# A change to a kernel

A Trainium2 kernel in Tile for eight cores. Each change is traced through the code before it is run; then its result is given, and at the end why.

## The inputs

From the reference program:

~~~python
D_MODEL = 1024
BATCH = 1
SEQ = 512
DEPTH = 2
GRID_W = 64
CTX_LEN = 256
N_MIXERS = 2
N_A_LAYERS = (DEPTH + N_MIXERS - 1) // N_MIXERS
N_B_LAYERS = DEPTH // N_MIXERS
DN_ALPHA = (2.0 * DEPTH) ** 0.25
DN_BETA = (8.0 * DEPTH) ** -0.25
LN_EPS = 1e-5
CHUNK = 128
ROWS_PER_CHUNK = CHUNK // GRID_W
A_WIDTH = D_MODEL
A_HEADS = 8
A_GROUP = A_WIDTH // A_HEADS
GLA_HEADS = 4
GLA_DK = D_MODEL // 2 // GLA_HEADS
GLA_DV = D_MODEL // GLA_HEADS
GLA_QK = GLA_HEADS * GLA_DK
GLA_V = GLA_HEADS * GLA_DV
GLA_GATE_RANK = 16
GLA_TAU = 16.0
GLA_CHUNK = 64
GLA_IN = 2 * GLA_QK + 2 * GLA_V + 2 * GLA_GATE_RANK
PEER_HEADS = 8
PEER_NKEYS = 128
PEER_EXPERTS = PEER_NKEYS * PEER_NKEYS
PEER_QDIM = 128
PEER_HALF = PEER_QDIM // 2
PEER_TOPK = 16
PEER_BLOCK = 128
kernel_name = "hybrid_chunkmlp_gla_peer_prefix_dit"
_drawn_inputs = setup_float32
def setup_float32(seed: int = 0) -> dict:
    key = jax.random.key(0)
    ks = jax.random.split(key, 24)
    f32 = jnp.float32
    def nrm(k, shape, s):
        return jax.random.normal(k, shape, f32) * s
    d = D_MODEL
    return {
        "x": nrm(ks[0], (BATCH, SEQ, d), 1.0),
        "c": nrm(ks[1], (BATCH, d), 1.0),
        "ctx": nrm(ks[2], (BATCH, CTX_LEN, d), 1.0),
        "c_ctx": nrm(ks[3], (d,), 1.0),
        "w_mod": nrm(ks[4], (DEPTH, d, 6 * d), 0.5 * d ** -0.5),
        "b_mod": nrm(ks[5], (DEPTH, 6 * d), 0.01),
        "ln_g": 1.0 + nrm(ks[6], (DEPTH, 2, d), 0.01),
        "ln_b": nrm(ks[7], (DEPTH, 2, d), 0.01),
        "a_w_in": nrm(ks[8], (N_A_LAYERS, d, 2 * A_WIDTH), d ** -0.5),
        "a_norm_g": 1.0 + nrm(ks[9], (N_A_LAYERS, A_WIDTH), 0.01),
        "a_norm_b": nrm(ks[10], (N_A_LAYERS, A_WIDTH), 0.01),
        "a_w_s": nrm(ks[11], (N_A_LAYERS, A_HEADS, CHUNK, CHUNK), CHUNK ** -0.5),
        "a_b_s": 1.0 + nrm(ks[12], (N_A_LAYERS, A_HEADS, CHUNK), 0.01),
        "a_w_out": nrm(ks[13], (N_A_LAYERS, A_WIDTH, d), DN_BETA * A_WIDTH ** -0.5),
        "b_w_in": nrm(ks[14], (N_B_LAYERS, d, GLA_IN), d ** -0.5),
        "b_w_gate": nrm(ks[15], (N_B_LAYERS, 2, GLA_GATE_RANK, GLA_QK), GLA_GATE_RANK ** -0.5),
        "b_gate_bias": nrm(ks[16], (N_B_LAYERS, 2, GLA_QK), 0.01),
        "b_gn_g": 1.0 + nrm(ks[17], (N_B_LAYERS, GLA_V), 0.01),
        "b_w_out": nrm(ks[18], (N_B_LAYERS, GLA_V, d), DN_BETA * GLA_V ** -0.5),
        "p_w_q": nrm(ks[19], (DEPTH, d, PEER_HEADS * PEER_QDIM), d ** -0.5),
        "p_keys": nrm(ks[20], (DEPTH, 2, PEER_NKEYS, PEER_HALF), PEER_HALF ** -0.5),
        "p_u": nrm(ks[21], (DEPTH, PEER_EXPERTS, d), d ** -0.5),
        "p_v": nrm(ks[22], (DEPTH, PEER_EXPERTS, d), DN_BETA),
    }
def setup_float32(seed=0):
    import zlib
    import numpy as np
    out = dict(_drawn_inputs(seed))
    spreads = {}
    factors = {'ctx': 6.189,
     'c_ctx': 8.0,
     'b_mod': 4.544,
     'a_norm_g': 37.309,
     'a_norm_b': 40.541,
     'a_b_s': 42.475,
     'b_w_gate': 3.952,
     'b_gate_bias': 8.0,
     'b_gn_g': 64.0}
    for name, (base, spread) in spreads.items():
        noise = np.random.default_rng([zlib.crc32(name.encode()), seed]).standard_normal(out[name].shape)
        drawn = base * np.exp(spread * noise) if base else spread * noise
        out[name] = __import__('jax').numpy.asarray(drawn.astype(out[name].dtype))
    for name, factor in factors.items():
        out[name] = (out[name] * factor).astype(out[name].dtype)
    return out
def setup_inputs():
    return {k: jnp.asarray(v).astype(jnp.bfloat16) for k, v in setup_float32(0).items()}
~~~

## The kernel

This version passes the check below. Parts that the changes do not touch are left out, as marked.

~~~python
import math
from concourse import mybir, bass
AF = mybir.ActivationFunctionType
OP = mybir.AluOpType
BF = mybir.dt.bfloat16
F32 = mybir.dt.float32
I32 = mybir.dt.int32
U16 = mybir.dt.uint16
GROUPS = [list(range(8))]
ALPHA = 4.0 ** 0.25
EPS = 1e-5
ALL8 = ("core_a", "core_b", "hbm")
# ... lines 13 to 26 left out
class K:
    def __init__(self, tc, ins, outs):
        self.tc, self.nc, self.ins, self.out = tc, tc.nc, ins, outs[0]
    def xchg(self, out, in_, stream=None, **kw):
        with self.tc.collective(replica_groups=GROUPS, shared_outs=[out], sems=1, stream=stream) as cc:
            (recv,) = cc.sems
            inc = cc.remote_dma_broadcast_einops(out, in_, remote_sem=recv, **kw)
            cc.wait_inc(recv, inc, acquire=[out])
    def xreduce(self, out, in_, pattern, stream=None):
        with self.tc.collective(replica_groups=GROUPS, shared_outs=[out], shared_ins=[in_], sems=1, stream=stream) as cc:
            (recv,) = cc.sems
            inc = cc.remote_dma_broadcast_einops(out, in_, remote_sem=recv, reduce=pattern, op=OP.add)
            cc.wait_inc(recv, inc, acquire=[out], acquire_for_writing=[in_])
    def big(self, dt=F32, n=1024):
# ... lines 41 to 78 stand in the diff
        nc.vector.tensor_copy(self.sel[:, 1:2], par[:])
        nc.vector.tensor_scalar(self.sel[:, 0:1], self.sel[:, 1:2], -1.0, 1.0, OP.mult, OP.add)
        nc.vector.memset(self.sel[32:33, 1:2], 1.0)
        self.selb = cp.tile([33, 96], F32, name="selb")
        nc.vector.tensor_copy(self.selb[:, 0:64], self.sel[:, 0:1].to_broadcast([33, 64]))
        nc.vector.tensor_copy(self.selb[:, 64:96], self.sel[:, 1:2].to_broadcast([33, 32]))
    def vectors(self):
        nc, cp, ins = self.nc, self.cp, self.ins
        rows = cp.tile([72, 128], BF, name="vrows")
        nc.vector.memset(rows[:], 0.0)
        nc.scalar.dma_start(out=rows[64:65, :], in_=ins["c"][:, :])
        nc.scalar.dma_start(out=rows[65:66, :], in_=ins["c_ctx"][:].unsqueeze(0))
        nc.scalar.dma_start(out=rows[0:32, :], in_=ins["ln_g"][:, :, :].rearrange("l j (k p) -> (l j k) p", p=128))
        nc.scalar.dma_start(out=rows[32:64, :], in_=ins["ln_b"][:, :, :].rearrange("l j (k p) -> (l j k) p", p=128))
        nc.scalar.dma_start(out=rows[66:67, :], in_=ins["a_norm_g"][:, :])
        nc.scalar.dma_start(out=rows[67:68, :], in_=ins["a_norm_b"][:, :])
        nc.sync.dma_start(out=rows[68:70, :], in_=ins["b_gate_bias"][0, :, bass.ds(self.head * 128, 128)])
        nc.scalar.dma_start(out=rows[70:71, :], in_=ins["b_gn_g"][:, :])
        ps = self.sm(BF)
        nc.tensor.transpose(ps[:, 0:72], rows[:], self.idb[0:72, 0:72])
        self.vc = cp.tile([128, 72], F32, name="vc")
        nc.vector.tensor_copy(self.vc[:], ps[:, 0:72])
        self.lng = lambda l, j: self.vc[:, (l * 2 + j) * 8:(l * 2 + j) * 8 + 8]
        self.lnb = lambda l, j: self.vc[:, 32 + (l * 2 + j) * 8:32 + (l * 2 + j) * 8 + 8]
        sc = cp.tile([128, 2], F32, name="sc")
        nc.scalar.activation(sc[:], self.vc[:, 64:66], AF.Silu)
        self.sc4 = cp.tile([128, 4], BF, name="sc4")
        nc.vector.tensor_copy(self.sc4[:, 0:2], sc[:])
        nc.vector.tensor_sub(self.sc4[:, 2:4], sc[:], self.sc4[:, 0:2])
    def mod_piece(self, l, c0, n):
# ... lines 109 to 112 left out
        for j in range(0, n, 512):
            ps = self.sm()
            nc.tensor.matmul(ps[0:4, :], lhsT=self.sc4[:], rhs=wm[:, j:j + 512], start=True, stop=True)
            nc.vector.tensor_copy(pm[:, j:j + 512], ps[0:4, :])
        rv = self.modp.tile([33, 2048], F32, name="rv", tag="rv", bufs=1)
        nc.gpsimd.dma_start(out=rv[32:33, 0:n], in_=self.ins["b_mod"][l:l + 1, c0:c0 + n])
        self.xchg(rv[0:32, 0:n], pm[:, 0:n], repeat="R p f -> S (R p) f")
        return rv
    def mod_cols(self, rv, off, name):
        nc = self.nc
        ps = self.sm()
        for k in range(8):
            nc.tensor.matmul(ps[:, 2 * k:2 * k + 2], lhsT=rv[:, off + k * 128:off + (k + 1) * 128], rhs=self.sel[:],
                             start=True, stop=True)
# ... lines 127 to 135 stand in the diff
                             start=True, stop=True)
            nc.scalar.copy(t[:, j * 512:(j + 1) * 512], ps[0:T, :])
        return t
    def gb(self, l, j, sh, s, name):
        nc = self.nc
        G = self.cp.tile([128, 8, 2], F32, name=name + "G")
        B = self.cp.tile([128, 8, 2], F32, name=name + "B")
        g = self.lng(l, j).unsqueeze(2).to_broadcast([128, 8, 2])
        b = self.lnb(l, j).unsqueeze(2).to_broadcast([128, 8, 2])
        nc.vector.scalar_tensor_tensor(G[:], s[:], 1.0, g, OP.add, OP.mult)
        nc.vector.scalar_tensor_tensor(B[:], s[:], 1.0, b, OP.add, OP.mult)
        nc.vector.tensor_add(B[:], B[:], sh[:])
        return G, B
    def load_ut(self, l):
# ... lines 150 to 156 stand in the diff
                nc.tensor.transpose(ps[:, k * 128:(k + 1) * 128], us[:, k * 128:(k + 1) * 128], self.idb[:])
            eng = nc.scalar.copy if et % 2 else nc.vector.tensor_copy
            eng(UT[:, et].rearrange("p k e -> p (k e)"), ps[:])
        return UT
    def load_keys(self, l):
        nc = self.nc
        kn = self.cp.tile([128, 2, 64], BF, name=f"kn{l}")
        nc.scalar.dma_start(out=kn[:], in_=self.ins["p_keys"][l].rearrange("h k d -> k h d"))
        ps = self.sm(BF)
        nc.tensor.transpose(ps[:, 0:128], kn[:].rearrange("p a b -> p (a b)"), self.idb[:])
        kb = self.cp.tile([128, 256], BF, name=f"kb{l}")
        nc.vector.memset(kb[:], 0.0)
# ... lines 169 to 174 stand in the diff
        for j in range(2):
# ... lines 176 to 185 stand in the diff
    def resid(self, n, l, j, T):
        nc = self.nc
        lr = self.lnp.tile([96, 2, 1024], BF, name="lr")
        nc.scalar.dma_start(out=lr[0:T, 0, :], in_=self.ins["ln_g"][l, j:j + 1, :].partition_broadcast(T))
        nc.scalar.dma_start(out=lr[0:T, 1, :], in_=self.ins["ln_b"][l, j:j + 1, :].partition_broadcast(T))
        x = n
        nc.gpsimd.tensor_mul(x[0:T, :], n[0:T, :], lr[0:T, 0, :])
        nc.gpsimd.tensor_add(x[0:T, :], x[0:T, :], lr[0:T, 1, :])
        return x
    def to_hT(self, n, T, G, B, pool, split):
        nc = self.nc
        ps = self.big()
# ... lines 198 to 200 left out
        h32 = pool.tile([128, 8, T], F32, name="h32", tag="P", bufs=2 if split else 1)
        for hb in range(2):
            src = ps[:, hb * 512:hb * 512 + 4 * T].rearrange("p (k t) -> p k t", t=T)
            ks = slice(hb * 4, hb * 4 + 4)
            for g, (a, b) in enumerate(((0, 64), (64, 96))[:1 if T == 64 else 2]):
                shp = [128, 4, b - a]
                nc.vector.tensor_mul(h32[:, ks, a:b], src[:, :, a:b], G[:, ks, g:g + 1].to_broadcast(shp))
                nc.vector.tensor_add(h32[:, ks, a:b], h32[:, ks, a:b], B[:, ks, g:g + 1].to_broadcast(shp))
        hl = pool.tile([128, 2, 8, T], BF, name="hhl", tag="Ws", bufs=2 if split else 1)
        hi, lo = hl[:, 0], hl[:, 1]
        nc.scalar.copy(hi, h32[:])
        if not split:
            return hi, None
        nc.vector.tensor_sub(lo, h32[:], hi)
        return hi, lo
    def chunk_mlp(self, pool):
        nc, ins = self.nc, self.ins
        rv = self.mod_piece(0, 0, 2048)
        wi = pool.tile([128, 8, 256], BF, name="wi")
        nc.sync.dma_start(out=wi[:, :, 0:128], in_=ins["a_w_in"][0, :, bass.ds(self.pid * 128, 128)].rearrange("(k p) c -> p k c", p=128))
# ... lines 221 to 227 stand in the diff
            for k in range(8):
                nc.tensor.transpose(ps[:, k * 128:(k + 1) * 128], xn[:, k * 128:(k + 1) * 128], self.idb[:])
            eng = nc.scalar.copy if t % 2 else nc.vector.tensor_copy
            eng(xT[:, :, t * 128:(t + 1) * 128], ps[:].rearrange("p (k t) -> p k t", t=128))
        ws = pool.tile([128, 128], BF, name="ws")
        nc.scalar.dma_start(out=ws[:], in_=ins["a_w_s"][0, 0, :, :])
        psw = self.sm(BF)
        nc.tensor.transpose(psw[:, 0:128], ws[:], self.idb[:])
        wsT = pool.tile([128, 128], BF, name="wsT")
        nc.vector.tensor_copy(wsT[:], psw[:, 0:128])
        bsb = pool.tile([128, 128], BF, name="bsb")
        nc.scalar.dma_start(out=bsb[:], in_=ins["a_b_s"][0, 0:1, :].partition_broadcast(128))
        psr = self.sm()
        nc.tensor.matmul(psr[:, 0:128], lhsT=self.ones[:], rhs=wsT[:], start=True, stop=True)
        cst = pool.tile([128, 128], F32, name="cst")
        nc.vector.scalar_tensor_tensor(cst[:], psr[:, 0:128], self.vc[:, 67:68], bsb[:], OP.mult, OP.add)
# ... lines 244 to 250 stand in the diff
        nc.vector.tensor_scalar(s1[:], s[:], 1.0, None, OP.add)
        shs = pool.tile([128, 8, 4], BF, name="shs")
        nc.vector.tensor_copy(shs[:, :, 0:2], sh[:])
        nc.vector.tensor_sub(shs[:, :, 2:4], sh[:], shs[:, :, 0:2])
        wsp = self.tabp.tile([128, 4, 8, 256], BF, name="wq", tag="wq", bufs=1)
        whi = [wsp[:, 0], wsp[:, 1]]
        wlo = [wsp[:, 2], wsp[:, 3]]
        for g in range(2):
            for k in range(8):
                nc.scalar.activation(whi[g][:, k, :], wi[:, k, :], AF.Copy, scale=s1[:, k, g:g + 1])
                nc.vector.scalar_tensor_tensor(wlo[g][:, k, :], wi[:, k, :], s1[:, k, g:g + 1], whi[g][:, k, :], OP.mult, OP.subtract)
        psc = self.sm()
# ... lines 263 to 268 left out
        psv = self.sm()
        for k in range(8):
            nc.tensor.matmul(psv[0:4, 0:128], lhsT=shs[:, k, :], rhs=wi[:, k, 128:256], start=k == 0, stop=k == 7)
        bv = pool.tile([4, 128], F32, name="bv")
        nc.vector.tensor_copy(bv[:], psv[0:4, 0:128])
        vg = pool.tile([128, 6, 128], F32, name="vg")
        stt = pool.tile([128, 6, 6], F32, name="stt")
        for t in range(6):
            g = 0 if t < 4 else 1
            ps = self.sm()
# ... lines 279 to 282 left out
            nc.tensor.matmul(ps[:, 0:128], lhsT=self.sel[0:4, g:g + 1].to_broadcast([4, 128]), rhs=bv[:], start=False, stop=True)
            nc.scalar.activation(vg[:, t, :], ps[:, 0:128], AF.Gelu_apprx_tanh)
            nc.vector.bn_stats(stt[:, t, :], vg[:, t, :])
        str_ = pool.tile([128, 8, 36], F32, name="str")
        self.xchg(str_[:], stt[:].rearrange("p a b -> p (a b)"), repeat="R p f -> S p R f")
        ug = pool.tile([128, 768], F32, name="ug")
        for g, (a, b) in enumerate(((0, 512), (512, 768))):
            ps = self.sm()
            for k in range(8):
                nc.tensor.matmul(ps[:, 0:b - a], lhsT=whi[g][:, k, 0:128], rhs=xT[:, k, a:b], start=k == 0, stop=False)
# ... lines 293 to 305 stand in the diff
        vhi = pool.tile([128, 6, 128], BF, name="vhi")
        vlo = pool.tile([128, 6, 128], BF, name="vlo")
        nc.scalar.copy(vhi[:], vn[:])
        nc.vector.tensor_sub(vlo[:], vn[:], vhi[:])
        us = pool.tile([128, 768], F32, name="us")
        for a, b in ((0, 4), (4, 6)):
            ps = self.sm()
            for t in range(a, b):
                o = ps[:, (t - a) * 128:(t - a + 1) * 128]
# ... lines 315 to 317 left out
            uv = us[:, a * 128:b * 128]
            nc.vector.scalar_tensor_tensor(uv.rearrange("p (t c) -> p t c", c=128), ps[:, 0:n * 128].rearrange("p (t c) -> p t c", c=128),
                                           self.vc[:, 66:67], cst[:].unsqueeze(1).to_broadcast([128, n, 128]), OP.mult, OP.add)
            nc.vector.tensor_mul(uv, uv, ug[:, a * 128:b * 128])
        uss = pool.tile([128, 8, 2, 96], BF, name="uss")
        for o, w, a in ((0, 64, 0), (64, 32, 512)):
            sv = us[:, a:a + 8 * w].rearrange("p (s t) -> p s t", t=w)
            nc.scalar.copy(uss[:, :, 0, o:o + w], sv)
            nc.vector.tensor_sub(uss[:, :, 1, o:o + w], sv, uss[:, :, 0, o:o + w])
        usr = pool.tile([128, 8, 192], BF, name="usr")
        self.xchg(usr[:], uss[:].rearrange("p s h t -> p s (h t)"), rearrange="R p S f -> S p R f")
        wo = self.tabp.tile([128, 8, 1024], BF, name="V", tag="V", bufs=1)
        nc.sync.dma_start(out=wo[:], in_=ins["a_w_out"][0].rearrange("(k p) d -> p k d", p=128))
        ps = self.big()
        for r in range(8):
            for h in range(2):
                for j in range(2):
                    nc.tensor.matmul(ps[0:96, j * 512:(j + 1) * 512], lhsT=usr[:, r, h * 96:(h + 1) * 96],
                                     rhs=wo[:, r, j * 512:(j + 1) * 512], start=r == 0 and h == 0, stop=r == 7 and h == 1)
        y = self.lnp.tile([96, 1024], F32, name="y")
        nc.vector.tensor_mul(y[:], ps[0:96, :], self.g1[0][:])
        nc.vector.scalar_tensor_tensor(y[:], xo[:], ALPHA, y[:], OP.mult, OP.add)
# ... lines 340 to 363 stand in the diff
        he = self.cp.tile([128, 8, 8 * T], BF, name="he", tag="he", bufs=1)
        self.xchg(he[:], hi.rearrange("p k t -> p (k t)"), repeat="R p f -> S p R f")
        xres = self.resid(n, l, 0, T)
        V = self.tabp.tile([128, 16, 1024], BF, name="V", tag="V", bufs=1)
        for q in range(4):
            nc.sync.dma_start(out=V[:, q * 4:(q + 1) * 4, :], in_=ins["p_v"][l, q * 512:(q + 1) * 512, :].rearrange("(e p) d -> p e d", p=128))
        psq = self.big()
        for h in range(8):
            o = psq[:, (h // 4) * 512 + (h % 4) * T:(h // 4) * 512 + (h % 4) * T + T]
            for k in range(8):
                w = self.wq[:, k, h * 128:(h + 1) * 128]
                nc.tensor.matmul(o, lhsT=w, rhs=hi[:, k, :], start=k == 0, stop=False)
                nc.tensor.matmul(o, lhsT=w, rhs=lo[:, k, :], start=False, stop=k == 7)
        qhl = pool.tile([128, 2, 2, 4 * T], BF, name="qhl", tag="P", bufs=2)
        qhi, qlo = qhl[:, 0], qhl[:, 1]
        qv = psq[:].rearrange("p (b f) -> p b f", b=2)[:, :, 0:4 * T]
        nc.scalar.copy(qhi, qv)
        nc.vector.tensor_sub(qlo, qv, qhi)
        sEs = [pool.tile([T, 4, 2, 128], F32, name=f"sE{i}", tag="Wr", bufs=2) for i in range(2)]
        for hp in range(4):
            ps = self.sm()
            for i in range(2):
                h = hp * 2 + i
                sl = slice((h % 4) * T, (h % 4) * T + T)
                o = ps[0:T, i * 256:(i + 1) * 256]
                nc.tensor.matmul(o, lhsT=qhi[:, h // 4, sl], rhs=self.kb[l][:], start=True, stop=False)
                nc.tensor.matmul(o, lhsT=qlo[:, h // 4, sl], rhs=self.kb[l][:], start=False, stop=True)
# ... lines 391 to 411 stand in the diff
                tmp = pool.tile([T, 128], F32, name="tk", tag="tk", bufs=3)
                sv = sEs[h // 4][:, h % 4, p, :]
                nc.vector.max(v1[:, h, p, 0:8], sv)
                nc.vector.match_replace(tmp[:], v1[:, h, p, 0:8], sv, NEG)
                nc.vector.max(v1[:, h, p, 8:16], tmp[:])
        idi = pool.tile([T, 8, 2, 16], I32, name="idi")
        nc.vector.tensor_scalar(idi[:], v1[:].bitcast(I32), 127, None, OP.bitwise_and)
        idx = idi[:].bitcast(F32)
        nc.vector.tensor_scalar(idx[:, :, 0], idi[:, :, 0], float(2 ** 22), float(2 ** 29), OP.mult, OP.add)
        nc.vector.tensor_scalar(idx[:, :, 1], idi[:, :, 1], float(2 ** 15), None, OP.mult)
        cs = pool.tile([T, 8, 50], F32, name="cs")
        ck = pool.tile([T, 8, 50], F32, name="ck")
        for dst, src, eng in ((cs, v1, nc.vector), (ck, idx, nc.gpsimd)):
            off = 0
            for a, na, nb in ((0, 1, 16), (1, 1, 8), (2, 1, 5), (3, 1, 4), (4, 1, 3), (5, 3, 2), (8, 8, 1)):
                if na == 1 or nb == 1:
                    m = max(na, nb)
                    eng.tensor_tensor(dst[:, :, off:off + m], src[:, :, 0, a:a + na].to_broadcast([T, 8, m]) if na == 1 else src[:, :, 0, a:a + na],
                                      src[:, :, 1, 0:nb] if na == 1 else src[:, :, 1, 0:1].to_broadcast([T, 8, m]), OP.add)
                    off += m
                else:
                    for aa in range(a, a + na):
                        eng.tensor_tensor(dst[:, :, off:off + nb], src[:, :, 0, aa:aa + 1].to_broadcast([T, 8, nb]), src[:, :, 1, 0:nb], OP.add)
                        off += nb
        cki = ck[:].bitcast(I32)
# ... lines 437 to 444 left out
        msk = pool.tile([T, 8, 50], F32, name="msk")
        nc.vector.tensor_tensor(msk[:], cs[:], t16[:, :, 15:16].to_broadcast([T, 8, 50]), OP.is_ge)
        e16 = pool.tile([T, 8, 16], F32, name="e16")
        nc.vector.tensor_tensor(e16[:], t16[:], mx.to_broadcast([T, 8, 16]), OP.subtract)
        ec = cs
        nc.vector.tensor_tensor(ec[:], cs[:], mx.to_broadcast([T, 8, 50]), OP.subtract)
# ... lines 451 to 453 left out
        nc.vector.tensor_reduce(Z[:], e16[:], mybir.AxisListType.X, OP.add)
        nc.vector.reciprocal(Z[:], Z[:])
        wb = pool.tile([T, 8, 50], BF, name="wb")
        nc.vector.tensor_tensor(wb[:], ec[:], Z[:].unsqueeze(2).to_broadcast([T, 8, 50]), OP.mult)
        wbi = pool.tile([T, 8, 50], I32, name="wbi")
        nc.vector.tensor_copy(wbi[:], wb[:].bitcast(U16))
        nc.vector.tensor_tensor(cki, cki, wbi[:], OP.bitwise_or)
        pk = ck
        nc.vector.tensor_mul(pk[:], pk[:], msk[:])
        p16 = pool.tile([T, 8, 16], F32, name="p16")
        for h in range(8):
            tmp = pool.tile([T, 50], F32, name="tk3", tag="tk", bufs=3)
            nc.vector.max(p16[:, h, 0:8], pk[:, h, :])
            nc.vector.match_replace(tmp[:], p16[:, h, 0:8], pk[:, h, :], 0.0)
            nc.vector.max(p16[:, h, 8:16], tmp[:])
        p16i = p16[:].bitcast(I32).rearrange("p h k -> p (h k)")
        un = pool.tile([T, 3, 128], I32, name="un")
        nc.vector.tensor_scalar(un[:, 0], p16i, 22, 127, OP.logical_shift_right, OP.bitwise_and)
        nc.vector.tensor_scalar(un[:, 1], p16i, 15, 127, OP.logical_shift_right, OP.bitwise_and)
        nc.vector.tensor_scalar(un[:, 2], p16i, 0x7FFF, None, OP.bitwise_and)
        ub = pool.tile([T, 3, 128], BF, name="ub")
        nc.vector.tensor_copy(ub[:, 0:2], un[:, 0:2])
        nc.vector.tensor_copy(ub[:, 2].bitcast(U16), un[:, 2])
# ... lines 477 to 515 stand in the diff
        return y
    def gla(self, n, pool):
        nc, ins = self.nc, self.ins
        wg = self.wg
        hi, _ = self.to_hT(n, 96, *self.GB1, pool, False)
        he = self.cp.tile([128, 8, 768], BF, name="he", tag="he", bufs=1)
        self.xchg(he[:], hi.rearrange("p k t -> p (k t)"), repeat="R p f -> S p R f")
        xres = self.resid(n, 0, 1, 64)
        wo = self.wob
        nc.sync.dma_start(out=wo, in_=ins["b_w_out"][0].rearrange("(k p) d -> p k d", p=128))
        hv = he[:].rearrange("p r (k t) -> p r k t", k=8)
# ... lines 527 to 532 left out
        for a, b, rhs in ((0, 512, lat), (512, 768, ctx)):
            ps = self.sm()
# ... lines 535 to 537 left out
        for d in range(2):
            for a, b in ((0, 512), (512, 768)):
                ps = self.sm()
                nc.tensor.matmul(ps[:, 0:b - a], lhsT=self.wgate[d * 32:d * 32 + 16, :], rhs=glT[d * 32:d * 32 + 16, a:b], start=True, stop=True)
                nc.scalar.activation(z[:, d, a:b], ps[:, 0:b - a], AF.Identity, bias=self.vc[:, 68 + d:69 + d])
        kf = pool.tile([128, 768], F32, name="kf")
        for a, b, rhs in ((0, 512, lat), (512, 768, ctx)):
            ps = self.sm()
            proj(ps[:, 0:b - a], 128, 128, rhs)
            nc.scalar.copy(kf[:, a:b], ps[:, 0:b - a])
        qf = pool.tile([128, 512], F32, name="qf")
        ps = self.sm()
# ... lines 550 to 554 left out
        nc.scalar.activation(ab[:], ab[:], AF.Ln, bias=1.0)
# ... lines 556 to 558 left out
        for d in range(2):
            nc.vector.tensor_tensor_scan(b[:, d], self.smask[:], g[:, d], 0.0, OP.mult, OP.add)
# ... lines 561 to 566 left out
        for d in range(2):
            nc.vector.tensor_tensor(t1[:, d].rearrange("p (n c) -> p n c", c=64), bend[:, d].unsqueeze(2).to_broadcast([128, 12, 64]), bch[:, d], OP.subtract)
# ... lines 569 to 587 left out
        for a, b_, rhs in ((0, 512, lat), (512, 768, ctx)):
            ps = self.sm()
            proj(ps[:, 0:b_ - a], 128, 256, rhs)
            nc.scalar.copy(vT[:, a:b_], ps[:, 0:b_ - a])
        vt = pool.tile([128, 6, 128], BF, name="vt")
        ps = self.sm(BF)
# ... lines 594 to 597 left out
        for t in range(6):
            ps = self.sm(BF)
# ... lines 600 to 603 left out
        for d in range(2):
            S = pool.tile([128, 128], F32, name=f"S{d}")
            order = [8, 9, 10, 11] + list(range(8)) if d == 0 else [11, 10, 9, 8] + list(range(7, -1, -1))
            for i, c in enumerate(order):
                if c < 8:
                    nc.scalar.copy(Sb[:, d, c], S[:])
                if i == 11:
                    break
                ps = self.sm()
                pr = slice((c % 2) * 64, (c % 2) * 64 + 64)
                nc.tensor.matmul(ps[:, 0:128], lhsT=ket[pr, c // 2, d, :], rhs=vt[pr, c // 2, :], start=True, stop=True)
                if i == 0:
                    nc.vector.tensor_copy(S[:], ps[:, 0:128])
                else:
                    nc.vector.scalar_tensor_tensor(S[:], S[:], dec[:, d, c:c + 1], ps[:, 0:128], OP.mult, OP.add)
        pso = self.big()
        for m in range(4):
            ts = slice(m * 128, (m + 1) * 128)
            ps = self.sm()
            for d in range(2):
                nc.tensor.matmul(ps[:, d * 128:(d + 1) * 128], lhsT=kin[:, d, ts], rhs=qin[:, d, ts], start=True, stop=True)
            at = pool.tile([128, 2, 128], BF, name="at", tag="at", bufs=2)
            nc.vector.tensor_tensor(at[:], ps[:, 0:256].rearrange("p (d c) -> p d c", d=2), self.gmask[:], OP.mult)
# ... lines 627 to 634 left out
        psr = self.sm()
# ... lines 636 to 638 left out
        nc.vector.tensor_scalar(snd[:, :, 1, :], sr[:].rearrange("p (s t) -> p s t", t=64), self.vc[:, 70:71], None, OP.mult)
        nc.vector.tensor_copy(snd[:, :, 0, :], pso[:, 0:512].rearrange("p (s t) -> p s t", t=64))
        rc = pool.tile([128, 8, 2, 64], BF, name="rc")
        self.xchg(rc[:].rearrange("p r a t -> p r (a t)"), snd[:].rearrange("p s a t -> p s (a t)"), rearrange="R p S f -> S p R f")
        ov = rc[:, :, 0, :].rearrange("p (h f) t -> p h f t", f=2)
        rvw = rc[:, :, 1, :].rearrange("p (h f) t -> p h f t", f=2)
        psm = self.sm()
        for f in range(2):
            nc.tensor.matmul(psm[:, 0:256], lhsT=self.inv256[:], rhs=ov[:, :, f, :], start=f == 0, stop=f == 1)
        oc = pool.tile([128, 4, 2, 64], F32, name="E", tag="E", bufs=3)
        mub = psm[:, 0:256].rearrange("p (h t) -> p h t", t=64)
        for f in range(2):
            nc.vector.tensor_tensor(oc[:, :, f, :], ov[:, :, f, :], mub, OP.subtract)
        sq = pool.tile([128, 4, 2, 64], BF, name="sq")
        nc.scalar.activation(sq[:], oc[:], AF.Square)
        psv = self.sm()
# ... lines 655 to 662 stand in the diff
            nc.vector.tensor_tensor(yr[:, :, f, :], oc[:, :, f, :], rvw[:, :, f, :], OP.mult)
        ps = self.big()
        for r in range(8):
            for j in range(2):
                nc.tensor.matmul(ps[0:64, j * 512:(j + 1) * 512], lhsT=yr[:, r // 2, r % 2, :], rhs=wo[:, r, j * 512:(j + 1) * 512],
                                 start=r == 0, stop=r == 7)
        y = self.lnp.tile([96, 1024], F32, name="y")
# ... lines 670 to 676 stand in the diff
        self.wob = vt[:, 0:8, :]
        nc.vector.memset(wg[:, :, 512:576], 0.0)
        w = ins["b_w_in"][0]
        for o, c, n in ((0, self.head * 128, 128), (128, self.head * 128 + 512, 128), (256, self.pid * 128 + 1024, 128),
                        (384, self.pid * 128 + 2048, 128)):
            nc.sync.dma_start(out=wg[:, :, o:o + n], in_=w[:, bass.ds(c, n)].rearrange("(k p) c -> p k c", p=128))
        for d in range(2):
            nc.sync.dma_start(out=wg[:, :, 512 + 32 * d:528 + 32 * d], in_=w[:, 3072 + 16 * d:3088 + 16 * d].rearrange("(k p) c -> p k c", p=128))
# ... lines 685 to 691 stand in the diff
        tc, nc, ins = self.tc, self.nc, self.ins
        self.pid = nc.sync.partition_id()
        self.head = nc.sync.snap(self.pid // 2)
        self.g1, self.g2 = [None, None], [None, None]
# ... lines 696 to 719 stand in the diff
                n = self.ln_core(y, 64)
                lr = self.lnp.tile([96, 2, 1024], BF, name="lr")
                nc.scalar.dma_start(out=lr[0:64, 0, :], in_=ins["ln_g"][1, 1:2, :].partition_broadcast(64))
                nc.scalar.dma_start(out=lr[0:64, 1, :], in_=ins["ln_b"][1, 1:2, :].partition_broadcast(64))
                nc.vector.tensor_mul(n[0:64, :], n[0:64, :], lr[0:64, 0, :])
                fo = pool.tile([64, 1024], BF, name="fo")
                nc.vector.tensor_add(fo[:], n[0:64, :], lr[0:64, 1, :])
                fr = pool.tile([64, 8, 1024], BF, name="G", tag="G")
                self.xchg(fr[:], fo[:], repeat="R p f -> S p R f")
# ... lines 729 to 731 left out
~~~

## The check

Each version is built for the chip and then run in the instruction-level simulator with its race detector on. The run must end, and the outputs must be finite and agree with the reference within bounds. A version can fail by a data race, a semaphore race, a deadlock, NaN or inf, wrong values, a read of memory that it has not written, or a refusal by the build. The simulator fills memory that was never written with NaN and refuses most reads of bytes that still belong to an earlier tile. Tile gives a tile its slot at its first write; tiles of one tag take their slots in the order in which the code first writes them, while other ready work may be reordered; a deadlock over slots is found when the kernel is built. The race detector takes semaphore waits and drains, with what follows from them, as order. Queue order serves between TensorE's matmuls and transposes, except in the row-tile case below; on another engine it does not order a compute instruction's write after an earlier compute instruction's read, whatever the distance. It also counts as data races, when nothing orders them, two engines on one PSUM bank and 32-partition quadrant, reads included; two matmuls from different row tiles of one tiling mode into one bank and quadrant; and two Pool instructions in which different Q7 cores both read or both write the same 16 partitions, the cores being counted from each operand's start partition. A wait on an engine's compute instruction covers its earlier compute instructions. Most reads of SBUF or PSUM bytes last written under another tensor's name are refused, padding included.

## Change 1, to the kernel above

~~~diff
--- before.py
+++ after.py
@@ -41,38 +41,38 @@
         return self.psb.tile([128, n], dt, name="big", tag="big")
     def sm(self, dt=F32):
         return self.pss.tile([128, 512 if dt == F32 else 1024], dt, name="sm", tag="sm")
-    def consts(self):
+    def consts(self, tp):
         nc, cp = self.nc, self.cp
-        ii = cp.tile([128, 128], I32, name="ii")
+        ii = tp.tile([128, 128], I32, name="ii")
         nc.gpsimd.iota(ii[:], [[1, 128]], base=0, channel_multiplier=0)
         pi = cp.tile([128, 1], I32, name="pi")
         nc.gpsimd.iota(pi[:], [[0, 1]], base=0, channel_multiplier=1)
-        iof = cp.tile([128, 128], F32, name="iof")
+        iof = tp.tile([128, 128], F32, name="iof")
         nc.vector.tensor_copy(iof[:], ii[:])
         pf = cp.tile([128, 1], F32, name="pf")
         nc.vector.tensor_copy(pf[:], pi[:])
-        self.iob = cp.tile([128, 128], BF, name="iob")
-        nc.vector.tensor_copy(self.iob[:], ii[:])
         self.idf = cp.tile([128, 128], F32, name="idf")
         nc.vector.tensor_scalar(self.idf[:], iof[:], pf[:], None, OP.is_equal)
         self.idb = cp.tile([128, 128], BF, name="idb")
         nc.vector.tensor_copy(self.idb[:], self.idf[:])
         self.ik = cp.tile([128, 2, 128], I32, name="ik")
         nc.vector.tensor_copy(self.ik[:], ii[:].unsqueeze(1).to_broadcast([128, 2, 128]))
-        jc = cp.tile([128, 1], F32, name="jc")
+        jc = tp.tile([128, 1], F32, name="jc")
         nc.vector.tensor_scalar(jc[:], pf[:], 64.0, None, OP.is_ge)
-        same = cp.tile([128, 128], F32, name="same")
+        same = tp.tile([128, 128], F32, name="same")
         nc.vector.tensor_scalar(same[:], iof[:], 64.0, jc[:], OP.is_ge, OP.is_equal)
         self.gmask = cp.tile([128, 2, 128], F32, name="gmask")
         nc.vector.tensor_scalar(self.gmask[:, 0, :], iof[:], pf[:], None, OP.is_ge)
         nc.vector.tensor_scalar(self.gmask[:, 1, :], iof[:], pf[:], None, OP.is_le)
         nc.vector.tensor_mul(self.gmask[:], self.gmask[:], same[:].unsqueeze(1).to_broadcast([128, 2, 128]))
+        self.io8 = cp.tile([128, 128, 8], BF, name="io8")
+        nc.vector.tensor_copy(self.io8[:], ii[:].unsqueeze(2).to_broadcast([128, 128, 8]))
         self.ones = cp.tile([128, 128], BF, name="ones")
         nc.vector.memset(self.ones[:], 1.0)
         self.inv256 = cp.tile([128, 128], BF, name="inv256")
         nc.vector.memset(self.inv256[:], 1.0 / 256.0)
-        self.mhalf = cp.tile([128, 256], F32, name="mhalf")
-        nc.vector.memset(self.mhalf[:], -0.5)
+        self.epst = cp.tile([128, 1], F32, name="epst")
+        nc.vector.memset(self.epst[:], EPS)
         par = cp.tile([33, 1], I32, name="par")
         nc.vector.tensor_scalar(par[:], pi[0:33, :], 1, None, OP.bitwise_and)
         self.sel = cp.tile([33, 2], F32, name="sel")
@@ -127,9 +127,8 @@
         t = self.cp.tile([128, 8, 2], F32, name=name)
         nc.vector.tensor_copy(t[:], ps[:, 0:16].rearrange("p (k g) -> p k g", g=2))
         return t
-    def mod_row(self, rv, off, T, name, dt):
-        nc = self.nc
-        t = self.cp.tile([T, 1024], dt, name=name)
+    def mod_row(self, rv, off, T, t):
+        nc = self.nc
         for j in range(2):
             ps = self.sm()
             nc.tensor.matmul(ps[0:T, :], lhsT=self.selb[:, 0:T], rhs=rv[:, off + j * 512:off + (j + 1) * 512],
@@ -150,7 +149,7 @@
         nc = self.nc
         UT = self.tabp.tile([128, 16, 8, 128], BF, name="UT", tag="UT", bufs=1)
         for et in range(16):
-            us = self.tabp.tile([128, 1024], BF, name="ust", tag="ust", bufs=3)
+            us = self.tabp.tile([128, 1024], BF, name="ust", tag="ust", bufs=2)
             nc.sync.dma_start(out=us[:], in_=self.ins["p_u"][l, et * 128:(et + 1) * 128, :])
             ps = self.sm(BF)
             for k in range(8):
@@ -169,6 +168,10 @@
         nc.vector.tensor_copy(kb[0:64, 0:128], ps[0:64, 0:128])
         nc.vector.tensor_copy(kb[64:128, 128:256], ps[64:128, 0:128])
         return kb
+    def rstd(self, out, var):
+        nc = self.nc
+        nc.scalar.activation(out, var, AF.Sqrt, bias=self.epst[0:out.shape[0], :])
+        nc.vector.reciprocal(out, out)
     def ln_core(self, y, T):
         nc = self.nc
         st = self.lnp.tile([T, 2, 6], F32, name="st")
@@ -176,10 +179,8 @@
             nc.vector.bn_stats(st[:, j, :], y[0:T, j * 512:(j + 1) * 512])
         mv = self.lnp.tile([T, 2], F32, name="mv")
         nc.vector.bn_aggr(mv[:], st[:].rearrange("p a b -> p (a b)"))
-        ve = self.lnp.tile([T, 1], F32, name="ve")
-        nc.vector.tensor_scalar(ve[:], mv[:, 1:2], EPS, None, OP.add)
         rs = self.lnp.tile([T, 1], F32, name="rs")
-        nc.gpsimd.tensor_tensor(rs[:], ve[:], self.mhalf[0:T, 0:1], OP.pow)
+        self.rstd(rs[:], mv[:, 1:2])
         n = self.lnp.tile([96, 1024], F32, name="n")
         nc.vector.tensor_scalar(n[0:T, :], y[0:T, :], mv[:, 0:1], rs[:], OP.subtract, OP.mult)
         return n
@@ -221,7 +222,7 @@
         nc.sync.dma_start(out=wi[:, :, 128:256], in_=ins["a_w_in"][0, :, bass.ds(self.pid * 128 + 1024, 128)].rearrange("(k p) c -> p k c", p=128))
         xT = self.cp.tile([128, 8, 768], BF, name="he", tag="he", bufs=1)
         for t in range(6):
-            xn = self.tabp.tile([128, 1024], BF, name="ust", tag="ust", bufs=3)
+            xn = self.tabp.tile([128, 1024], BF, name="ust", tag="ust", bufs=2)
             src = ins["x"][0, t * 128:(t + 1) * 128, :] if t < 4 else ins["ctx"][0, (t - 4) * 128:(t - 3) * 128, :]
             nc.scalar.dma_start(out=xn[:], in_=src)
             ps = self.sm(BF)
@@ -244,7 +245,6 @@
         xo = self.lnp.tile([96, 1024], BF, name="xo")
         nc.sync.dma_start(out=xo[0:64, :], in_=ins["x"][0, bass.ds(self.pid * 64, 64), :])
         nc.sync.dma_start(out=xo[64:96, :], in_=ins["ctx"][0, bass.ds(self.pid * 32, 32), :])
-        self.UT = self.load_ut(0)
         sh = self.mod_cols(rv, 0, "sh1c")
         s = self.mod_cols(rv, 1024, "s1c")
         s1 = pool.tile([128, 8, 2], F32, name="s1p")
@@ -293,13 +293,13 @@
                 nc.tensor.matmul(ps[:, 0:b - a], lhsT=wlo[g][:, k, 0:128], rhs=xT[:, k, a:b], start=False, stop=k == 7)
             nc.scalar.activation(ug[:, a:b], ps[:, 0:b - a], AF.Gelu_apprx_tanh, bias=bus[:, g:g + 1])
         self.mods0_rest()
+        self.mods1()
+        self.UT = self.load_ut(0)
         mv = pool.tile([128, 6, 2], F32, name="mv6")
         for t in range(6):
             nc.vector.bn_aggr(mv[:, t, :], str_[:, :, t * 6:(t + 1) * 6])
-        ve = pool.tile([128, 6], F32, name="ve6")
-        nc.vector.tensor_scalar(ve[:], mv[:, :, 1], EPS, None, OP.add)
         rs = pool.tile([128, 6], F32, name="rs6")
-        nc.gpsimd.tensor_tensor(rs[:], ve[:], self.mhalf[:, 0:6], OP.pow)
+        self.rstd(rs[:], mv[:, :, 1])
         vn = pool.tile([128, 6, 128], F32, name="vn")
         for t in range(6):
             nc.vector.tensor_scalar(vn[:, t, :], vg[:, t, :], mv[:, t, 0:1], rs[:, t:t + 1], OP.subtract, OP.mult)
@@ -340,24 +340,24 @@
         return y
     def mods0_rest(self):
         rv = self.mod_piece(0, 2048, 2048)
-        self.g1[0] = self.mod_row(rv, 0, 96, "g1_0", F32)
+        self.g1[0] = self.mod_row(rv, 0, 96, self.cp.tile([96, 1024], F32, name="g1_0"))
         self.sh2 = self.mod_cols(rv, 1024, "sh2c")
         rv = self.mod_piece(0, 4096, 2048)
         self.s2 = self.mod_cols(rv, 0, "s2c")
-        self.g2[0] = self.mod_row(rv, 1024, 96, "g2_0", F32)
+        self.g2[0] = self.mod_row(rv, 1024, 96, self.cp.tile([96, 1024], F32, name="g2_0"))
         self.GB2 = [self.gb(0, 0, self.sh2, self.s2, "m02"), None]
     def mods1(self):
         rv = self.mod_piece(1, 0, 2048)
         sh, s = self.mod_cols(rv, 0, "sh1c1"), self.mod_cols(rv, 1024, "s1c1")
         self.GB1 = self.gb(0, 1, sh, s, "m11")
         rv = self.mod_piece(1, 2048, 2048)
-        self.g1[1] = self.mod_row(rv, 0, 64, "g1_1", BF)
+        self.g1[1] = self.mod_row(rv, 0, 64, self.cp.tile([64, 1024], BF, name="g1_1"))
         sh = self.mod_cols(rv, 1024, "sh2c1")
         rv = self.mod_piece(1, 4096, 2048)
         s = self.mod_cols(rv, 0, "s2c1")
-        self.g2[1] = self.mod_row(rv, 1024, 64, "g2_1", BF)
+        self.g2[1] = self.mod_row(rv, 1024, 64, self.cp.tile([64, 1024], BF, name="g2_1"))
         self.GB2[1] = self.gb(1, 0, sh, s, "m12")
-    def peer(self, l, n, T, pool, mid=None):
+    def peer(self, l, n, T, pool):
         nc, ins = self.nc, self.ins
         NT = 8 * T
         hi, lo = self.to_hT(n, T, *self.GB2[l], pool, True)
@@ -391,21 +391,6 @@
             for i in range(2):
                 nc.vector.scalar_tensor_tensor(sEs[hp // 2][:, (hp % 2) * 2 + i].bitcast(I32), ps[0:T, i * 256:(i + 1) * 256].bitcast(I32).rearrange("p (a b) -> p a b", a=2),
                                                -128, self.ik[0:T], OP.bitwise_and, OP.bitwise_or)
-        G = pool.tile([128, 16, 8, T], BF, name="G")
-        for et in range(16):
-            ps = self.big()
-            for k in range(8):
-                w = self.UT[:, et, k, :]
-                if T == 96:
-                    for hf in range(2):
-                        nc.tensor.matmul(ps[:, hf * 512:hf * 512 + 384], lhsT=w, rhs=he[:, 4 * hf:4 * hf + 4, k * T:(k + 1) * T],
-                                         start=k == 0, stop=k == 7)
-                else:
-                    nc.tensor.matmul(ps[:, 0:512], lhsT=w, rhs=he[:, :, k * T:(k + 1) * T], start=k == 0, stop=k == 7)
-            if T == 96:
-                nc.scalar.activation(G[:, et].rearrange("p (b r) t -> p b (r t)", b=2), ps[:].rearrange("p (b f) -> p b f", b=2)[:, :, 0:384], AF.Gelu_apprx_tanh)
-            else:
-                nc.scalar.activation(G[:, et].rearrange("p r t -> p (r t)"), ps[:, 0:512], AF.Gelu_apprx_tanh)
         v1 = pool.tile([T, 8, 2, 16], F32, name="v1")
         for h in range(8):
             for p in range(2):
@@ -477,39 +462,59 @@
         pst = self.sm(BF)
         for i in range(3):
             nc.tensor.transpose(pst[:, i * 128:i * 128 + T], ub[:, i, :], self.idb[0:T, 0:T])
-        tl = pool.tile([128, 3, T], F32, name="tl")
+        tl = pool.tile([128, 3, T], BF, name="tl")
         nc.vector.tensor_copy(tl[:], pst[:, 0:384].rearrange("p (a b) -> p a b", a=3)[:, :, 0:T])
-        if mid is not None:
-            mid()
+        NG = T // 16
+        wr4 = self.tabp.tile([128, 4, 8, 256], BF, name="wq", tag="wq", bufs=1)
+        Wr = [wr4[:, g] for g in range(4)]
+        for g in range(4, NG):
+            w = pool.tile([128, 8, 256], BF, name="Wr", tag="Wr", bufs=2)
+            Wr.append(w[:])
+        for g in range(NG):
+            Ws = pool.tile([128, 8, 16, 16], BF, name="Ws", tag="Ws", bufs=2)
+            for t8 in range(2):
+                t0 = g * 16 + t8 * 8
+                A = pool.tile([128, 128, 8], BF, name="A", tag="A", bufs=2)
+                B = pool.tile([128, 128, 8], BF, name="B", tag="B", bufs=2)
+                bc = lambda i: tl[:, i, t0:t0 + 8].unsqueeze(1).to_broadcast([128, 128, 8])
+                nc.vector.tensor_tensor(B[:], self.io8[:], bc(1), OP.is_equal)
+                nc.vector.tensor_tensor(A[:], self.io8[:], bc(0), OP.is_equal)
+                nc.vector.tensor_tensor(A[:], A[:], bc(2), OP.mult)
+                for t4 in range(2):
+                    ps = self.sm()
+                    for tt in range(4):
+                        nc.tensor.matmul(ps[:, tt * 128:(tt + 1) * 128], lhsT=B[:, :, t4 * 4 + tt], rhs=A[:, :, t4 * 4 + tt], start=True, stop=True)
+                    q = t8 * 8 + t4 * 4
+                    nc.scalar.copy(Ws[:].rearrange("p s i t -> p (s i) t")[:, :, q:q + 4], ps[:].rearrange("p (t i) -> p i t", t=4))
+            self.xchg(Wr[g], Ws[:].rearrange("p s i t -> p s (i t)"), rearrange="R p S f -> S p R f")
+        G = pool.tile([128, 16, 8, T], BF, name="G")
+        for et in range(16):
+            ps = self.big()
+            for k in range(8):
+                w = self.UT[:, et, k, :]
+                if T == 96:
+                    for hf in range(2):
+                        nc.tensor.matmul(ps[:, hf * 512:hf * 512 + 384], lhsT=w, rhs=he[:, 4 * hf:4 * hf + 4, k * T:(k + 1) * T],
+                                         start=k == 0, stop=k == 7)
+                else:
+                    nc.tensor.matmul(ps[:, 0:512], lhsT=w, rhs=he[:, :, k * T:(k + 1) * T], start=k == 0, stop=k == 7)
+            if T == 96:
+                nc.scalar.activation(G[:, et].rearrange("p (b r) t -> p b (r t)", b=2), ps[:].rearrange("p (b f) -> p b f", b=2)[:, :, 0:384], AF.Gelu_apprx_tanh)
+            else:
+                nc.scalar.activation(G[:, et].rearrange("p r t -> p (r t)"), ps[:, 0:512], AF.Gelu_apprx_tanh)
         red = self.lnp.tile([96, 1024], BF, name="red")
-        for gi in range(T // 16):
-            Ws = pool.tile([128, 8, 16, 16], BF, name="Ws", tag="Ws", bufs=2)
-            for t4 in range(4):
-                ps = self.sm()
-                for tt in range(4):
-                    t = gi * 16 + t4 * 4 + tt
-                    A = pool.tile([128, 128], BF, name="A", tag="A", bufs=4)
-                    B = pool.tile([128, 128], BF, name="B", tag="B", bufs=4)
-                    nc.vector.tensor_scalar(A[:], self.iob[:], tl[:, 0, t:t + 1], tl[:, 2, t:t + 1], OP.is_equal, OP.mult)
-                    nc.vector.tensor_scalar(B[:], self.iob[:], tl[:, 1, t:t + 1], None, OP.is_equal)
-                    nc.tensor.matmul(ps[:, tt * 128:(tt + 1) * 128], lhsT=B[:], rhs=A[:], start=True, stop=True)
-                nc.scalar.copy(Ws[:].rearrange("p s i t -> p (s i) t")[:, :, t4 * 4:(t4 + 1) * 4],
-                               ps[:].rearrange("p (t i) -> p i t", t=4))
-            Wr = pool.tile([128, 8, 256], BF, name="Wr", tag="Wr", bufs=2)
-            self.xchg(Wr[:], Ws[:].rearrange("p s i t -> p s (i t)"), rearrange="R p S f -> S p R f")
+        for g in range(NG):
             P = pool.tile([128, 16, 8, 16], BF, name="P", tag="P", bufs=2)
-            gs = G[:, :, :, gi * 16:(gi + 1) * 16]
-            for r in range(8):
-                nc.vector.tensor_mul(P[:, :, r], gs[:, :, r], Wr[:, r].rearrange("p (i t) -> p i t", t=16))
+            nc.vector.tensor_mul(P[:], G[:, :, :, g * 16:(g + 1) * 16], Wr[g].rearrange("p r (i t) -> p i r t", t=16))
             ps = self.big()
             for e in range(16):
                 for j in range(2):
-                    nc.tensor.matmul(ps[:, j * 512:(j + 1) * 512], lhsT=P[:, e].rearrange("p r t -> p (r t)"), rhs=V[:, e, j * 512:(j + 1) * 512],
-                                     start=e == 0, stop=e == 15)
+                    nc.tensor.matmul(ps[:, j * 512:(j + 1) * 512], lhsT=P[:, e].rearrange("p r t -> p (r t)"),
+                                     rhs=V[:, e, j * 512:(j + 1) * 512], start=e == 0, stop=e == 15)
             pt = pool.tile([128, 1024], BF, name="pt", tag="pt", bufs=2)
             nc.scalar.copy(pt[:, 0:512], ps[:, 0:512])
             nc.vector.tensor_copy(pt[:, 512:1024], ps[:, 512:1024])
-            self.xreduce(red[gi * 16:(gi + 1) * 16, :], pt[:], "R (S j) f -> S j f")
+            self.xreduce(red[g * 16:(g + 1) * 16, :], pt[:], "R (S j) f -> S j f", stream="red")
         y = self.lnp.tile([96, 1024], F32, name="y")
         nc.vector.tensor_mul(y[0:T, :], red[0:T, :], self.g2[l][:])
         nc.vector.scalar_tensor_tensor(y[0:T, :], xres[0:T, :], ALPHA, y[0:T, :], OP.mult, OP.add)
@@ -655,8 +660,7 @@
         for f in range(2):
             nc.tensor.matmul(psv[:, 0:256], lhsT=self.inv256[:], rhs=sq[:, :, f, :], start=f == 0, stop=f == 1)
         ve = pool.tile([128, 256], F32, name="veg")
-        nc.vector.tensor_scalar(ve[:], psv[:, 0:256], EPS, None, OP.add)
-        nc.gpsimd.tensor_tensor(ve[:], ve[:], self.mhalf[:], OP.pow)
+        self.rstd(ve[:], psv[:, 0:256])
         yr = pool.tile([128, 4, 2, 64], BF, name="yr")
         for f in range(2):
             nc.vector.tensor_tensor(oc[:, :, f, :], oc[:, :, f, :], ve[:].rearrange("p (h t) -> p h t", t=64), OP.mult)
@@ -670,7 +674,7 @@
         nc.vector.tensor_mul(y[0:64, :], ps[0:64, :], self.g1[1][:])
         nc.vector.scalar_tensor_tensor(y[0:64, :], xres[0:64, :], ALPHA, y[0:64, :], OP.mult, OP.add)
         return y
-    def load_gla(self):
+    def load_gla(self, pool):
         nc, ins = self.nc, self.ins
         vt = self.tabp.tile([128, 16, 1024], BF, name="V", tag="V", bufs=1)
         wg = self.wg = vt[:, 8:13, :].rearrange("p a b -> p (a b)")[:, 0:4608].rearrange("p (k c) -> p k c", c=576)
@@ -685,7 +689,7 @@
         self.wgate = self.cp.tile([48, 128], BF, name="wgate")
         for d in range(2):
             nc.sync.dma_start(out=self.wgate[32 * d:32 * d + 16, :], in_=ins["b_w_gate"][0, d, :, bass.ds(self.head * 128, 128)])
-        self.smask = self.cp.tile([128, 768], BF, name="smask")
+        self.smask = pool.tile([128, 768], BF, name="smask")
         nc.vector.memset(self.smask[:], 1.0)
         nc.vector.memset(self.smask[:].rearrange("p (n c) -> p n c", c=64)[:, :, 0:1], 0.0)
     def run(self):
@@ -696,24 +700,23 @@
         with tc.sbuf_pool(name="cp", bufs=1) as self.cp, tc.sbuf_pool(name="lnp", bufs=1) as self.lnp, \
                 tc.sbuf_pool(name="tabp", bufs=1) as self.tabp, \
                 tc.psum_pool(name="psb", bufs=2) as self.psb, tc.psum_pool(name="pss", bufs=4) as self.pss:
-            self.consts()
-            self.vectors()
             with tc.sbuf_pool(name="modp", bufs=1) as self.modp, tc.sbuf_pool(name="mlp", bufs=1) as pool:
+                self.consts(pool)
+                self.vectors()
                 y = self.chunk_mlp(pool)
                 self.kb = [self.load_keys(0), self.load_keys(1)]
                 self.wq = self.tabp.tile([128, 8, 1024], BF, name="wq", tag="wq", bufs=1)
                 nc.sync.dma_start(out=self.wq[:], in_=ins["p_w_q"][0].rearrange("(k p) d -> p k d", p=128))
                 n = self.ln_core(y, 96)
-                self.mods1()
             with tc.sbuf_pool(name="peer0", bufs=1) as pool:
                 y = self.peer(0, n, 96, pool)
                 n = self.ln_core(y, 96)
             with tc.sbuf_pool(name="gla", bufs=1) as pool:
-                self.load_gla()
-                self.UT = self.load_ut(1)
+                self.load_gla(pool)
+                y = self.gla(n, pool)
                 self.wq = self.tabp.tile([128, 8, 1024], BF, name="wq", tag="wq", bufs=1)
                 nc.sync.dma_start(out=self.wq[:], in_=ins["p_w_q"][1].rearrange("(k p) d -> p k d", p=128))
-                y = self.gla(n, pool)
+                self.UT = self.load_ut(1)
                 n = self.ln_core(y, 64)
             with tc.sbuf_pool(name="peer1", bufs=1) as pool:
                 y = self.peer(1, n, 64, pool)
~~~

### Trace

1. Hunks in the diff's order.
 - `consts(tp)`: `ii`, `iof`, `jc`, `same` go to the pool passed in; `iob` and `mhalf` go; `io8` [128,128,8] BF and `epst` [128,1] F32 come.
 - `mod_row`: destination tile is passed in.
 - `load_ut`, `xn`: tag `ust` 3 → 2 slots.
 - `rstd`: Sqrt on ScalarE, then reciprocal on VectorE. It replaces the pow in `ln_core`, `chunk_mlp` and `gla`.
 - `load_ut(0)` and `mods1` now follow `mods0_rest`, inside `chunk_mlp`.
 - `peer`: `mid` goes; G loop moves after the W exchange; `tl` becomes BF; A/B become [128,128,8]; four Wr pieces sit in tag `wq`; P is one multiply; `xreduce` uses stream "red".
 - `smask` moves to the gla pool. Layer 1's `wq` and `load_ut(1)` follow `gla`.

2. Are the moved constants still live where read? `ii` is read for `iof`, `ik`, `io8`, and `iof` for `idf`, `same`, `gmask`, all inside `consts`. `par` reads `pi`, still in `cp`. The `mlp` pool is open when `self.consts(pool)` runs. `smask` is written by two memsets in `load_gla(pool)`, called before `self.gla(n, pool)`, whose scan reads it. No printed line still reads `iob` or `mhalf`; the left-out lines cannot be checked.

3. `rstd`: `epst` is memset to EPS for 128 partitions, and `self.epst[0:out.shape[0], :]` gives 96, 64 or 128 rows. `mv[:, :, 1]` is [128,6], matching `rs`. In `gla`, `psv[:, 0:256]` is PSUM read by ScalarE and written to SBUF, which is legal. 1/sqrt(var+EPS) equals the old pow(-0.5). The in-place reciprocal reads and writes the same elements. The Trainium skill's ScalarE page gives sqrt a loose generation budget but measures 58 ULP over [1,2), far below bf16 noise.

4. `mod_row`: four calls pass tiles [96,1024] F32 twice and [64,1024] BF twice, with the old names. It writes `t[:, j*512...]` for j=0,1 with `ps[0:T, :]`, and still returns t. `mods1` assigns `self.GB2[1]`; `self.GB2 = [..., None]` was set in `mods0_rest` one line earlier. `modp` is still open. `rv` has one slot: each piece's rows and columns are read before the next piece is written in code order, so no read of an older `rv` follows.

5. Tag `wq`, one slot of 16384 bytes. Writers in order: `wsp`, `self.wq` (layer 0), `wr4`, `self.wq` (layer 1), `wr4`. `wsp` is last read by the ug matmuls, before `self.wq`. `self.wq` is last read in the `psq` loop, above `wr4`. `wr4` is last read by the P multiply in the second loop. Layer 1's load comes after `gla`. No tile waits on a later one, so no slot cycle. Each `wr4[:, g]` is 8*256*2 = 4096 bytes, filled whole by its own exchange with `shared_outs=[out]`.

6. Tag `Wr`, 2 slots of 4096: `sEs` 0 and 1, then for T=96 the pieces g=4,5 (NG=6). `sEs` ends in the `match_replace` loop, so both slots free before g=4 is written. For T=64, NG=4 and none is taken. Holding all six pieces until the second loop needs exactly 4+2 places, so nothing blocks. `Ws` with 2 slots cycles: g=2 waits for exchange 0, which needs only its own peers' Wr[0] places.

7. W values. `io8[p,i,t]=i`. `bc(i)` takes `tl[:, i, t0:t0+8]` broadcast to [128,128,8], so token t0+t varies innermost. B compares with row 1, A with row 0 times row 2, as before. First trip g=0,t8=0,t4=0: tokens 0..3, q=0. Middle g=2,t8=1,t4=0: t0=40, token 40+tt, q=8, i.e. 32+8+tt. Last g=5,t8=1,t4=1: t0=88, tokens 92..95, q=12. `ps` columns tt*128 land at `q:q+4`, covering 0..15 over four copies. BF `tl` loses nothing: indices ≤127 and the third row is already a bf16 pattern. The in-place A multiply touches equal elements; 1*w and 0*w are exact.

8. Are the strided operands legal? `B[:, :, t4*4+tt]` steps 8 elements along the partition, base partition 0, K=M=N=128. The tensor-engine page allows such column steps even for fast weight load. Each of the four matmuls is a complete one with `start=True` into disjoint columns of one bank; clearing bits does not clear data, and nothing accumulates there.

9. P multiply. P is [128,16,8,16]; G's slice has steps 8T, T, 1; `Wr[g]` as "p i r t" has steps 16, 256, 1. Is that too many dimensions? The Trainium skill's page on VectorE operands and state names tensor_tensor's layout as three 3-D patterns, and the SBUF page carries the partition count outside the step/count pairs. Three free dimensions fit. Element (i,r,t) pairs G[i,r,g*16+t] with Wr[r, i*16+t], as the old per-r loop did.

10. The G loop after the exchanges: `he` has one slot in `cp`, held through G, and is next written in `gla`. UT layer 0 is read here and replaced only by `load_ut(1)` after `gla`. G is filled for et 0..15 before P reads it. Tag `P` goes h32, qhl, P; all earlier uses end by the score matmuls.

11. `stream="red"`: six reduces write `red[g*16:(g+1)*16]`, each acquired by `cc.wait_inc(recv, inc, acquire=[out], acquire_for_writing=[in_])`. `pt` reuse at g=2 has that acquire for g=0. All cores run one program, so the per-stream order agrees. The Trainium skill does not say what a stream does; the printed waits are unchanged.

12. Space in peer0, the tight phase, in bytes padded to 32. `tabp`: UT 32768 + V 32768 + wq 16384 + ust 4096 = 86016. `cp`: consts 5920, vectors 608, columns 512, rows 12288, gb 384, kn/kb 1536, he 12288, wgate 256 = 33792. `lnp`: lr, n, y 12288, xo and red 4096, small 128 = 16512. Sum 136320.
 Peer: P, Ws, Wr 24576; G 24576; A, B 8192; pt 4096; tk 1536 = 62976. Then v1, idi 2048; cs, ck, msk 4800; e16, p16 1024; Z 32; wb 800; wbi 1600; un 1536; ub 768; tl 576 = 13184. `t16` lies in left-out lines; at [T,8,16] F32 it is 512. Total 212992.

13. That is exactly 208*1024, the usable size the SBUF page gives as about 208 KiB. The sum does not exceed it, but an unseen extra tile would. The mlp phase gains 1568 bytes of temporaries against a smaller `cp` and `ust`; the gla phase shrinks. The exact fit is a risk, not a found refusal.

14. PSUM: `big` 2*2 banks plus `sm` 4 is 8, unchanged. The split copy of `ps` to `pt` puts ScalarE on the first bank and VectorE on the second.

15. Weighing: no race, stale read or changed value was found. The riskiest new access is the exchange into `wr4[:, g]` over the slot `self.wq` held. It is closed by the `psq` matmuls standing before `wr4` in one tag and by `shared_outs=[out]`. The remaining doubts are the space total at the limit and the new stream. The forecast is a pass.

Verdict before the run: it passes the check (chance of passing: 80 in 100).

### Result

The version was refused by the build.

~~~text
ValueError: Not enough space for pool "peer0" with 74.875 kb per partition, max_allocated=0 in MemoryType.SB. There was 74.71875 kb per partition left
Pool allocated at kernel.py:781
~~~

## Why change 1 failed

Another version passed the same check. Against the failing version:

~~~diff
--- before.py
+++ after.py
@@ -452,7 +452,7 @@
             nc.vector.match_replace(tmp[:], p16[:, h, 0:8], pk[:, h, :], 0.0)
             nc.vector.max(p16[:, h, 8:16], tmp[:])
         p16i = p16[:].bitcast(I32).rearrange("p h k -> p (h k)")
-        un = pool.tile([T, 3, 128], I32, name="un")
+        un = pool.tile([T, 3, 128], I32, name="msk", tag="msk")
         nc.vector.tensor_scalar(un[:, 0], p16i, 22, 127, OP.logical_shift_right, OP.bitwise_and)
         nc.vector.tensor_scalar(un[:, 1], p16i, 15, 127, OP.logical_shift_right, OP.bitwise_and)
         nc.vector.tensor_scalar(un[:, 2], p16i, 0x7FFF, None, OP.bitwise_and)
~~~

The rule comes from the message: a pool's padded total per partition must fit what the open pools leave. `peer0` needs 74.875 kb = 76672 bytes; 74.71875 kb = 76512 are left, so 160 are missing.

The printed shapes give the same need. The tags P, Ws, Wr take 24576, `G` 24576, `A` and `B` 8192, `pt` 4096, `tk` 1536 and the small tiles 13184; with `t16` as [T,8,16] F32, 512, the sum is 76672.

The change causes the shortage. `A` and `B` go from four slots of 256 bytes each to two of 2048, adding 6144, while `tl` in BF saves 576: `peer0` grows by 5568. Outside it, `cp` loses 4384 (`ii`, `iof`, `jc`, `same`, `iob`, `mhalf`, `smask`) and gains 2080 (`io8`, `epst`). The tag `ust` frees 2048 and `ve` in `lnp` 32. That releases 4384, so the net loss is 1184 against a spare that works out at 1024 before the change.

The repair gives `un` the tag `msk`. Its 1536 bytes share the 1600-byte slot, the need falls to 75136, and 1376 bytes stay free. This is a cure: the last read of the mask, `nc.vector.tensor_mul(pk[:], pk[:], msk[:])`, precedes the first write of `un`.

On a chip. The build refuses this version, so no program exists and nothing reaches a chip.

The trace in hindsight. Step 13 went wrong: "That is exactly 208*1024, the usable size the SBUF page gives as about 208 KiB. The sum does not exceed it". The page's figure is approximate; the step took it as an exact limit. Step 12's sum for `peer0` was right to the byte, once `t16` was counted. Its 136320 bytes for the other pools plus the 76512 left make 212832, which is 160 below 212992. Whether those bytes are reserved or belong to a tile not printed, the message does not show.

Before the run, the printed code showed that the change overspent: 5568 more in `peer0` against 4384 released, a net 1184 in a phase filled to the assumed ceiling. No step formed that difference. Step 15 named the space as a doubt, yet the forecast stayed at 80.

Step 13 also says that the mlp phase gains 1568 bytes of temporaries. It overlooked the dropped `ve6`, padded to 32, so the net is 1536.

To carry over. When a change widens working tiles and pays for them by moving or dropping constants, add up the net change in bytes for each phase in which the pools are open together, padding included. A total that lands exactly on the approximate 208 KiB of the SBUF page should count as a likely refusal.
